# A change to a kernel

A Trainium2 kernel in raw Bass. Each change is traced through the code before it is run; then its result is given, and at the end why.

## The inputs

From the reference program:

~~~python
D_MODEL = 1024
BATCH = 1
SEQ = 512
DEPTH = 2
MIX_WIDTH = D_MODEL
ATTN_HEAD_DIM = 128
ATTN_HEADS = (MIX_WIDTH // 2) // ATTN_HEAD_DIM
ATTN_WIDTH = ATTN_HEADS * ATTN_HEAD_DIM
IDX_HEADS = 8
IDX_HEAD_DIM = 64
TOPK_MAX = 256
LRU_WIDTH = MIX_WIDTH - ATTN_WIDTH
LRU_BLOCKS = 8
LRU_BLOCK = LRU_WIDTH // LRU_BLOCKS
CONV_WIDTH = 4
LRU_C = 8.0
D_FF = 4 * D_MODEL
ROPE_THETA = 10000.0
Q_BLOCK = 128
LN_EPS = 1e-5
N_MOD = 6
SPLIT_SIZES = (ATTN_WIDTH, ATTN_WIDTH, ATTN_WIDTH,
               IDX_HEADS * IDX_HEAD_DIM, IDX_HEAD_DIM, IDX_HEADS,
               LRU_WIDTH, LRU_WIDTH)
IN_COLS = sum(SPLIT_SIZES)
kernel_name = "hymba_dsa_rglru_deepnorm_adaln"
~~~

The reference program's inputs, by name, type and shape:

~~~text
x: float32 [1, 512, 1024]
c: float32 [1, 1024]
positions: int32 [1, 512]
w_mod: float32 [2, 1024, 6144]
b_mod: float32 [2, 6144]
w_in: float32 [2, 1024, 3144]
conv_w: float32 [2, 4, 512]
conv_b: float32 [2, 512]
w_gate_a: float32 [2, 8, 64, 64]
b_gate_a: float32 [2, 512]
w_gate_x: float32 [2, 8, 64, 64]
b_gate_x: float32 [2, 512]
lru_lambda: float32 [2, 512]
g_attn_out: float32 [2, 512]
g_lru_out: float32 [2, 512]
w_out: float32 [2, 1024, 1024]
ln1_g: float32 [2, 1024]
ln1_b: float32 [2, 1024]
w_up: float32 [2, 1024, 4096]
w_down: float32 [2, 4096, 1024]
ln2_g: float32 [2, 1024]
ln2_b: float32 [2, 1024]
~~~

## The kernel

This version passes the check below. Parts that the changes do not touch are left out, as marked.

~~~python
import numpy as np
import concourse.bass as bass
from concourse import mybir
from contextlib import ExitStack
F32 = mybir.dt.float32
F32R = mybir.dt.float32r
I32 = mybir.dt.int32
ALU = mybir.AluOpType
ACT = mybir.ActivationFunctionType
AX_X = mybir.AxisListType.X
P = 128
DEPTH, D, T, DFF = 2, 1024, 512, 4096
DK = D // P
TT = T // P
HEADS, DH = 4, 128
IDX_HEADS, IDX_DH = 8, 64
TOPK = min(256, T // 4)
AW = HEADS * DH
LW = D - AW
LT = LW // P
CONV = 4
LRU_C = 8.0
LN_EPS = 1e-5
ALPHA = (2.0 * DEPTH) ** 0.25
THETA = 10000.0
SCALE = DH ** -0.5
BIG = 3.0e38
TAKEN = -3.4e38
MASKED = 2.0 ** 100
COL = {}
_at = 0
for _name, _n in (("q", AW), ("k", AW), ("v", AW), ("qi", IDX_HEADS * IDX_DH), ("kiwi", IDX_DH + IDX_HEADS),
                  ("xr", LW), ("yg", LW)):
    COL[_name] = _at
    _at += _n
KIWI = IDX_DH + IDX_HEADS
PRE = ["qi", "xr", "v", "k", "q", "yg", "out0", "out1"]
CHUNK = ["up0", "up1", "down0", "down1"]
NC = DFF // D
PAIRS = 4
GROUPS = len(PRE) + NC * len(CHUNK)
OUT_ORDER = [4, 5, 6, 7, 0, 1, 2, 3]
# ... lines 43 to 49 stand in the diff
for _name, _n in (("b_mod", 6 * DK), ("conv_w", CONV * LT), ("conv_b", LT), ("b_gate_a", LT), ("b_gate_x", LT),
                  ("lru_lambda", LT), ("g_attn_out", HEADS), ("g_lru_out", LT), ("ln1_g", DK), ("ln1_b", DK),
                  ("ln2_g", DK), ("ln2_b", DK)):
    VEC[_name] = (_at, _n)
    _at += _n
NV = _at
MODS_NEXT = 2 * DK
MODS_LATE = 4 * DK
NEXT_PAIRS, LATE_PAIRS, MOD_PAIRS = DK, 2 * DK, 3 * DK
FIRST_STAGES = DK // 2
MOD_ROWS = LATE_PAIRS // 2
QUAD = 32
QUADS = P // QUAD
UNITS = [(i, h) for i in range(TT) for h in range(HEADS)]
SCORE_BANKS = (5, 6, 4)
def score_bank(u):
    return SCORE_BANKS[u % len(SCORE_BANKS)]
IDX = [(i, h) for i in range(1, TT) for h in range(IDX_HEADS)]
_pre = {b: [n + str(b) for n in PRE[:6]] for b in range(4)}
for _b in (0, 1):
    _pre[_b] += [f"o{i}" for i in range(TT) if i % 2 == _b]
for _b in (2, 3):
    _pre[_b] += [f"pt{u}" for u in range(len(UNITS)) if u % 2 == _b - 2]
for _b in range(4):
    _pre[_b] += [f"out0{_b}"]
_pre[4] = (["kiwi", "wi"] + [f"vt{m}" for m in range(HEADS)] + [f"gr{m}" for m in range(LT)] +
# ... lines 76 to 85 left out
def uses_before(b, name, l, c=None):
    per = len(_pre[b]) + NC * len(_chunk[b]) + len(_post[b])
    if c is not None:
        return l * per + c * len(_chunk[b]) + (len(_pre[b]) + _chunk[b].index(name) + 1)
    if name in _post[b]:
        return l * per + (len(_pre[b]) + NC * len(_chunk[b]) + _post[b].index(name) + 1)
    return l * per + (_pre[b].index(name) + 1)
# ... lines 93 to 103 left out
def trunk_kernel(nc, A, out):
    ctx = ExitStack()
    with ctx:
# ... lines 107 to 149 left out
        xr_at = place(4 * LT * (T + CONV - 1))
        xr = sb("xr", [P, LT, T + CONV - 1], F32, xr_at)
# ... lines 152 to 156 left out
        xc = sb("xc", [P, LT, T], F32, xc_at)
        first_mod = [sb(f"first_mod{n}", [P, DK, 2 * P], F32, at) for n, at in enumerate(
# ... lines 159 to 211 left out
        banks = [ctx.enter_context(nc.psum_tensor(f"bank{b}", [P, T], F32)) for b in range(8)]
# ... lines 213 to 220 left out
        lo_turn = sem("lo_turn")
# ... lines 222 to 236 left out
        conv_done, lru_exp, lru_m, lru_sqrt, lru_out = (sem(n) for n in ("conv_done", "lru_exp", "lru_m", "lru_sqrt", "lru_out"))
# ... lines 238 to 257 left out
        class Chain:
            def __init__(self, eng, s):
                self.eng, self.s, self.n = eng, s, 0
            def __call__(self, ins):
                ins.then_inc(self.s, 1)
                self.n += 1
            def settle(self):
                if self.n:
                    self.eng.wait_ge(self.s, self.n)
# ... lines 267 to 278 left out
        def vcol(name, j=0, n=1, src=vec):
            at, _ = VEC[name]
            return vec[:, at + j:at + j + n]
# ... lines 282 to 299 left out
        def _(sp):
            def load_pair(src, l, name, p, c=None):
                g = group_at(name, l, c)
                sp.wait_ge(lo_split, g * PAIRS + (p + 1))
                sp.sem_inc(loads_begun, 1)
                sp.dma_start(raw[:, p, :, :], src).then_inc(raw_in[p], 16)
# ... lines 306 to 316 left out
            def layer(l):
                for name in PRE[:6]:
# ... lines 319 to 321 left out
                    if name == "qi":
                        sp.wait_ge(full_s[7], uses_before(7, "out13", l))
                        sp.wait_ge(mod_used, 4)
                        sp.sem_inc(loads_begun, 1)
                        sp.dma_start(kiwi_raw[:, :, :], A["w_in"][l, :, COL["kiwi"]:COL["kiwi"] + KIWI]
                                     .rearrange("(k p) n -> p k n", p=P)).then_inc(kiwi_in, 16)
                for j, name in enumerate(PRE[6:]):
# ... lines 329 to 356 left out
        def _(pool):
# ... lines 358 to 363 left out
                pool.dma_start(xs[:, :, s * 2 * P:(s + 1) * 2 * P], A["x"][0, :, s * 2 * P:(s + 1) * 2 * P]
                               .rearrange("(n p) d -> p n d", p=P)).then_inc(x_in[s], 16)
            for s in range(FIRST_STAGES):
                load_stage(s)
            gp.memset(causal[:, :], 0.0).then_inc(p_const, 1)
            pool.wait_ge(p_const, 3)
            last_block = causal[:, (TT - 1) * P:]
            gp.affine_select(out=last_block, in_=last_block, compare_op=ALU.is_ge, fill=-BIG, base=0,
                             pattern=[[-1, P]], channel_multiplier=1).then_inc(p_const, 1)
            gp.memset(ones_d[:, :], 1.0 / D).then_inc(p_const, 1)
            gp.memset(blk[:, :, :, :], 0.0).then_inc(p_const, 1)
            gp.memset(eps[:, :], LN_EPS).then_inc(p_const, 1)
            pool.wait_ge(p_const, 7)
            def layer(l):
                pool.wait_ge(full_s[7], uses_before(7, "out13", l))
                for g, name in enumerate(("w_gate_a", "w_gate_x")):
                    for par in range(2):
                        pool.dma_start(blk[64 * par:64 * par + 64, g, :, 64 * par:64 * par + 64],
                                       A[name][l, :, :, :].rearrange("(t two) c d -> two c t d", two=2)[par])\
                            .then_inc(gate_in, 16)
                def low_part(name, p):
                    g = group_at(name, l)
                    pool.wait_ge(lo_turn, l * len(POOL_LO) * PAIRS + POOL_LO.index(name) * PAIRS + (p + 1))
                    pool.wait_ge(hi_split, g * PAIRS + (p + 1))
                    pool.wait_ge(lo_split, g * PAIRS + (PAIRS + p))
# ... lines 389 to 395 stand in the diff
                                   .rearrange("(k p) n -> p k n", p=P)).then_inc(mod_in[n % MR], 16)
                    for name, p in lows_after.get(n, ()):
                        low_part(name, p)
                    if n == LATE_PAIRS - 5:
                        for m in range(LT):
                            pool.wait_ge(decay_done, l * LT + (m + 1))
                            if m >= 2:
                                pool.wait_ge(lru_m, l * LT + (m - 1))
                            gp.tensor_tensor(lru_a2[:, m % 2, :], lru_a[:, m, :], lru_a[:, m, :], ALU.mult).then_inc(lru_squared, 1)
                    if n == LATE_PAIRS - 2:
                        pool.wait_ge(lru_out, l * LT + LT)
                        low_part(*lows[11])
                def next_loads(c):
                    for n in range(2):
                        pool.wait_ge(mod_used, l * MOD_PAIRS + c * 2 + (NEXT_PAIRS + LATE_PAIRS + n + 1 - MR))
                        pool.dma_start(mod_raw[:, n, :, :], A["w_mod"][l + 1, :, bass.ds(c * T + 2 * n * P, 2 * P)]
                                       .rearrange("(k p) n -> p k n", p=P)).then_inc(mod_in[n], 16)
                def sums(at):
                    for m in range(1, DK - 1):
                        pool.wait_ge(ln_sq_s, at * DK + (m + 1))
                        if m > 1:
                            pool.wait_ge(ln_q_s, at * (DK - 2) + (1 + m))
                        gp.tensor_tensor(ln_q[:, :], ln_q[:, :], ln_sq[:, m % 2, :], ALU.add).then_inc(ln_q_s, 1)
                if l < DEPTH - 1:
                    next_loads(0)
                sums(l * 2)
                if l < DEPTH - 1:
                    with pool.Fori(0, NC - 1) as c:
                        next_loads(c + 1)
                sums(l * 2 + 1)
            layers(pool, layer)
            for k, n in enumerate(RIGHT_ORDER):
                y = ys[:, n, T:2 * T]
                pool.wait_ge(y_scaled, k + 1)
                gp.tensor_tensor(y, y, b_last[:, T:2 * T], ALU.add).then_inc(y_right, 1)
        @block.tensor
        def _(pe):
            mm = nc.tensor.matmul
            def turn(dst, src, idn):
                return nc.tensor.transpose(dst, src, idn)
# ... lines 436 to 489 left out
            def group(name, l, hi, lo, ready, c=None, order=range(DK), mods_before=None, spaced=False, between=None):
# ... lines 491 to 500 left out
                for upto, steps in parts:
                    for n, (p, s, m) in enumerate(steps):
# ... lines 503 to 556 left out
            def spread(b, name, l, src):
                pe.wait_ge(free_s[b], uses_before(b, name, l))
                for t in range(TT):
                    last = mm(banks[b][:, t * P:(t + 1) * P], src[:, t:t + 1].broadcast_to([P, P]), ident[:, :], start=True, stop=True)
# ... lines 561 to 573 left out
            def last_norm(l, n):
                def add(col, src, first=False, stop=False):
                    for t in range(TT):
                        last = mm(banks[4][:, col + t:col + t + 1], src[:, t * P:(t + 1) * P], ones_d[:, 0:1],
# ... lines 578 to 597 left out
            def layer_norm(l, tail, n):
                def add(col, src, first=False, stop=False):
                    for t in range(TT):
                        last = mm(banks[4][:, col + t:col + t + 1], src[:, t * P:(t + 1) * P], ones_d[:, 0:1],
# ... lines 602 to 618 left out
                keep_busy(LN_FILL)
            def layer(l):
                def turn_mods():
                    pe.wait_ge(mod_rows_s, l + 1)
                    pe.sem_inc(turns_begun, 1)
# ... lines 624 to 666 left out
                group("xr", l, a_high, a_low, nothing, between={
# ... lines 668 to 678 left out
                def gate_pair(m):
                    def run():
                        pe.wait_ge(gate_in, l * 64 + 64)
                        pe.wait_ge(conv_done, l * LT + (m + 1))
                        for g, (b, name) in enumerate(((4, f"gr{m}"), (5, f"gi{m}"))):
                            pe.wait_ge(free_s[b], uses_before(b, name, l))
                            mm(banks[b][:, :], blk[:, g, m, :], xc[:, m, :], start=True, stop=True).then_inc(full_s[b], 1)
# ... lines 686 to 699 left out
                def turned(u):
                    i, h = UNITS[u]
                    b = 2 + u % 2
                    pe.wait_ge(free_s[score_bank(u)], uses_before(score_bank(u), f"s{u}", l) + 1)
                    pe.wait_ge(free_s[b], uses_before(b, f"pt{u}", l))
                    for j in range(i + 1):
                        last = turn(banks[b][:, j * P:(j + 1) * P], probs[:, u % 3, j * P:(j + 1) * P], ident[:, :])
                    last.then_inc(full_s[b], 1)
                def values(u):
                    i, h = UNITS[u]
                    b = i % 2
                    pe.wait_ge(free_s[2 + u % 2], uses_before(2 + u % 2, f"pt{u}", l) + 1)
                    if h == 0:
                        pe.wait_ge(free_s[b], uses_before(b, f"o{i}", l))
                    for j in range(i + 1):
                        last = mm(banks[b][:, h * DH:(h + 1) * DH], probs_t[:, u % 2, j * P:(j + 1) * P],
                                  v[:, j, h * DH:(h + 1) * DH], start=(j == 0), stop=(j == i))
                    last.then_inc(full_s[b] if h == HEADS - 1 else pv_done, 1)
                def lru_sums():
                    pe.wait_ge(sq_added, l * (LT - 1) + (LT - 1))
                    pe.wait_ge(free_s[4], uses_before(4, "lms", l))
                    for t in range(TT):
                        last = mm(banks[4][:, t:t + 1], sq_l[:, 0, t * P:(t + 1) * P], ones_d[:, 0:1], start=True, stop=True)
                    last.then_inc(full_s[4], 1)
                late_mod(l, 12)
                pe.wait_ge(rope_done, l * 13 + 13)
# ... lines 726 to 740 stand in the diff
                        b = 5 + i % 2
                        pe.wait_ge(root_diag_s, l * TT + (i + 1))
                        pe.wait_ge(free_s[b], uses_before(b, f"at{i}", l))
                        for h in range(HEADS):
                            last = mm(banks[b][:, h * P:(h + 1) * P], an[:, i, h * DH:(h + 1) * DH], root_diag[:, i % 2, :],
                                      start=True, stop=True)
                        last.then_inc(full_s[b], 1)
                    return run
                late_mod(l, 14)
                turn_tile(0)()
                turn_tile(1)()
                pe.wait_ge(roots_ready, l * 3 + 1)
                spread(4, "lrb", l, mix_root[:, 0:TT])
                late_mod(l, 15)
                group("out0", l, mix_hi, mix_lo, mix_ready(l * (5 * DK)), order=OUT_ORDER, between={10: turn_tile(2), 12: turn_tile(3)})
                turn_mods()
                group("out1", l, mix_hi, mix_lo, nothing, order=OUT_ORDER, mods_before=l * (NC + 1) + 2, spaced=True)
                layer_norm(l, "", l * 2 + 1)
                def chunk(l, c, last):
                    group("up0", l, a_high, a_low, a_ready(l * 2 * DK + DK), c)
                    group("up1", l, a_high, a_low, nothing, c)
                    group("down0", l, b_high, b_low, b_ready(l * (5 * DK) + DK + c * DK), c)
                    if l < DEPTH - 1:
                        pe.wait_ge(free_s[7], uses_before(7, "down13", l, c))
                        for n in range(2):
# ... lines 766 to 776 left out
        def _(act):
            af = nc.scalar.activation
            act.dma_start(c_rows[:, :], A["c"].rearrange("b (t p) -> (b t) p", p=P)).then_inc(p_in_c, 16)
            for name, (at, n) in VEC.items():
                src = A[name]
                if name == "conv_w":
                    src = src.rearrange("l j (t p) -> (j t) l p", p=P)
                else:
                    src = src.rearrange("l (t p) -> t l p", p=P)
                act.dma_start(stage[at:at + n, :, :], src).then_inc(p_in_b if name == "b_mod" else p_in_small, 16)
# ... lines 787 to 798 left out
            def lambdas():
# ... lines 800 to 803 left out
                af(spt[:, 0, :, :], spt[:, 0, :, :], ACT.Exp, scale=-1.0).then_inc(p_sin, 1)
            def split_hi(name, l, p, c=None):
# ... lines 806 to 818 left out
                for src, hi, _ in pair_views(name, p):
                    last = af(hi, src, ACT.Copy)
                last.then_inc(hi_split, 1)
            def a_tile(l, blk, kk):
# ... lines 823 to 826 left out
                if kk:
                    af(full[:, kk % 2, :], x[:, kk, :], ACT.Identity, bias=b, scale=g)
                af(a_hi[:, kk, :], x[:, kk, :], ACT.Identity, bias=b, scale=g).then_inc(a_hi_s, 1)
            def first_stage(s):
# ... lines 831 to 836 left out
                for kk in (2 * s, 2 * s + 1):
                    src, g, b = banks[5 + kk % 2][:, :], gains[:, 0, kk:kk + 1], gains[:, 1, kk:kk + 1]
                    act.wait_ge(x_turned, kk + 1)
                    act.wait_ge(a_lo_s, kk + 1)
                    af(full[:, kk % 2, :], src, ACT.Identity, bias=b, scale=g)
                    af(a_hi[:, kk, :], src, ACT.Identity, bias=b, scale=g).then_inc(a_hi_s, 1)
                for kk in (2 * s, 2 * s + 1):
                    af(x[:, kk, :], banks[5 + kk % 2][:, :], ACT.Copy, scale=ALPHA).then_inc(x_scaled, 1)
            def scale_residual(blk, tiles=range(DK)):
                for kk in tiles:
                    af(x[:, kk, :], x[:, kk, :], ACT.Identity, bias=gains[:, 4 * blk + 3, kk:kk + 1],
                       scale=gains[:, 4 * blk + 2, kk:kk + 1]).then_inc(x_scaled, 1)
# ... lines 849 to 863 left out
            def layer(l):
                if l == 0:
                    for s in range(FIRST_STAGES):
# ... lines 867 to 871 left out
                        if s == 2:
                            act.wait_ge(p_ang, 1)
                            for dst, src in ((sin_m, 0), (sin_i, 1), (cos_m, 2), (cos_i, 3)):
                                af(dst[:, :], ang[:, src, :], ACT.Sin).then_inc(p_sin, 1)
# ... lines 876 to 898 left out
                def rope_tile(name, dst, m, scale=1.0, half=64):
                    r = ring_of(name, m)
                    act.wait_ge(full_s[m], uses_before(m, f"{name}{m}", l) + 1)
                    af(dst, banks[m][:, :], ACT.Copy, scale=scale)
                    ring_free(name, m)
                    for at in range(0, P, 2 * half):
                        af(ring[at:at + half, r, :], banks[m][at + half:at + 2 * half, :], ACT.Copy, scale=scale)
                        last = af(ring[at + half:at + 2 * half, r, :], banks[m][at:at + half, :], ACT.Copy, scale=scale)
                    last.then_inc(free_s[m], 1)
                def qi_out():
                    half = IDX_DH // 2
                    for m in range(4):
                        r = ring_of("qi", m)
                        act.wait_ge(qi_cos, l * 4 + (m + 1))
                        ring_free("qi", m)
                        for at in range(0, P, 2 * half):
                            af(ring[at:at + half, r, :], banks[m][at + half:at + 2 * half, :], ACT.Copy)
                            last = af(ring[at + half:at + 2 * half, r, :], banks[m][at:at + half, :], ACT.Copy)
                        last.then_inc(free_s[m], 1)
                act.wait_ge(vec_ready, l + 1)
                slot(l, "xr", qi_out)
                ring_free("kiwi")
                ring_free("kiwi_swapped")
                act.wait_ge(full_s[4], uses_before(4, "kiwi", l) + 1)
                af(ring[0:KIWI, ring_of("kiwi"), :], banks[4][0:KIWI, :], ACT.Copy)
                af(ring[0:32, ring_of("kiwi_swapped"), :], banks[4][32:64, :], ACT.Copy)
                af(ring[32:64, ring_of("kiwi_swapped"), :], banks[4][0:32, :], ACT.Copy).then_inc(free_s[4], 1)
# ... lines 926 to 931 stand in the diff
                        act.wait_ge(a_lo_s, l * 2 * DK + (DK + 2))
                    for h in heads:
                        u = IDX.index((i, h))
                        b = 5 + u % 2
                        act.wait_ge(full_s[b], uses_before(b, f"idx{u}", l) + 1)
                        act.wait_ge(idx_acc, l * len(IDX) + (u + 1))
                        af(rel[:, u % 2, 0:(i + 1) * P], banks[b][:, 0:(i + 1) * P], ACT.Relu).then_inc(free_s[b], 1)
                split_hi("v", l, 0)
                act.wait_ge(full_s[4], uses_before(4, "wi", l) + 1)
                af(wi[:, :, :].rearrange("p t h -> p (t h)"), banks[4][:, 0:TT * IDX_HEADS], ACT.Copy,
                   scale=IDX_HEADS ** -0.5).then_inc(free_s[4], 1)
                def scale_some(n):
                    if l:
                        scale_residual(0, range(2 * n, 2 * n + 2))
                scale_some(0)
                split_hi("v", l, 1)
                scale_some(1)
                idx_relu(1, range(0, 4))
                split_hi("v", l, 2)
                scale_some(2)
                idx_relu(1, range(4, 8))
                scale_some(3)
                xr_out()
                split_hi("v", l, PAIRS - 1)
                def yg_out():
# ... lines 957 to 987 left out
                def gate_out(m):
                    for b, name, dst, bias in ((4, "gr", th, "b_gate_a"), (5, "gi", gi, "b_gate_x")):
                        act.wait_ge(full_s[b], uses_before(b, f"{name}{m}", l) + 1)
                        af(dst[:, m, :], banks[b][:, :], ACT.Sigmoid, bias=vcol(bias, m)).then_inc(free_s[b], 1)
# ... lines 992 to 1000 left out
                def decay(m):
                    act.wait_ge(free_s[4], uses_before(4, f"gr{m}", l) + 1)
                    af(lru_a[:, m, :], th[:, m, :], ACT.Exp, scale=neg_sp[:, m:m + 1]).then_inc(decay_done, 1)
                    act.wait_ge(decay_done, l * LT + (m + 1))
                    af(th[:, m, :], th[:, m, :], ACT.Tanh, scale=vcol("lru_lambda", m)).then_inc(lru_exp, 1)
# ... lines 1006 to 1017 left out
                def expo(u):
# ... lines 1019 to 1024 left out
                    af(probs[:, u % 3, 0:n], banks[b][:, 0:n], ACT.Exp, bias=negm[:, u:u + 1],
# ... lines 1026 to 1045 left out
                for u in range(len(UNITS)):
# ... lines 1047 to 1053 left out
                    if u in (6, 8, 10, 12):
                        m = u // 2 - 3
                        act.wait_ge(lru_out, l * LT + (m + 1))
                        af(sq_l[:, m, :], xc[:, m, :], ACT.Square).then_inc(sq_ready, 1)
# ... lines 1058 to 1060 left out
                def lru_high(m):
                    act.wait_ge(m_full, l * LT + (m + 2))
                    af(lru_hi[:, m, :], xc[:, m, :], ACT.Copy).then_inc(b_hi_s, 1)
                def attn_high(i):
                    b = 5 + i % 2
                    act.wait_ge(free_s[b], uses_before(b, f"at{i}", l) + 1)
                    af(attn_hi[:, :, i * P:(i + 1) * P], by_head(at_full[:, i % 2, :]), ACT.Copy).then_inc(b_hi_s, 1)
                lru_high(0)
                lru_high(1)
                mix_roots(l * 4 + 2, 2 * TT - 1, 2 * TT)
                lru_high(2)
                lru_high(3)
                for i in range(TT):
                    attn_high(i)
                act.wait_ge(mod_used, l * MOD_PAIRS + (NEXT_PAIRS + LATE_PAIRS))
                af(mod_rows[:, :], banks[7][:, :], ACT.Copy).then_inc(mod_rows_s, 1)
                def out_out(j):
                    def run():
                        ln_squares(l, l * 2, range(4 * j, 4 * j + 4), f"out{j}")
                    return run
                slot(l, "out1", out_out(0))
                split_hi("up0", l, 0, 0)
                split_hi("up0", l, 1, 0)
                out_out(1)()
                root(l * 4 + 3)
                act.wait_ge(gains_ready, l * 2 + 2)
                for kk in range(DK):
                    a_tile(l, 1, kk)
                    if kk == 1:
# ... lines 1090 to 1096 stand in the diff
                            act.wait_ge(ff_sq, l * (NC * DK) + c * DK + (2 + t + 1))
                            if t == 0:
                                act.wait_ge(full_s[7], uses_before(7, "up13", l, c))
                            af(b_hi[:, t, :], ffsq[:, t % 2, :], ACT.Copy).then_inc(b_hi_s, 1)
                        def run():
                            for m in range(4):
                                t = 4 * j + m
                                b = bank_set(f"up{j}") + m
                                act.wait_ge(full_s[b], uses_before(b, f"up{j}{m}", l, c) + 1)
                                act.wait_ge(ff_sq, l * (NC * DK) + c * DK + (t + 1))
                                af(relu[:, t % 2, :], banks[b][:, :], ACT.Relu).then_inc(free_s[b], 1)
                                if m:
                                    hi(t - 1)
                            hi(4 * j + 3)
                        return run
                    slot(l, "up1", hidden(0), c)
                    slot(l, "down0", hidden(1), c)
                    if not last:
                        slot(l, "down1", lambda: None, c)
                        slot(l, "up0", lambda: None, c + 1)
                    else:
                        base = l * 2 + 1
                        slot(l, "down1", lambda: ln_squares(l, base, range(4), "down0", c), c)
                        if l < DEPTH - 1:
                            split_hi("qi", l + 1, 0)
# ... lines 1122 to 1127 left out
            for n in RIGHT_ORDER:
                b = 4 + n
                act.wait_ge(y_turned[b], 1)
                af(banks[b][:, :], banks[b][:, :], ACT.Identity, bias=stat[:, 4, n:n + 1],
                   scale=stat[:, 3, n:n + 1]).then_inc(y_centred, 1)
        @block.vector
        def _(ve):
            v_ = nc.vector
            step = Chain(ve, dve_step)
            tt, ts, stt = v_.tensor_tensor, v_.tensor_scalar, v_.scalar_tensor_tensor
            for s in full_s + free_s + [m_full]:
                ve.sem_inc(s, 1)
            ve.sem_inc(lo_split, PAIRS)
            ve.sem_inc(pair_used, PAIRS - 1)
            ve.sem_inc(a_lo_s, 2)
            ve.sem_inc(ff_sq, 2)
            ve.sem_inc(idx_acc, 2)
            ve.sem_inc(ln_q_s, 2)
            ve.sem_inc(xn_ready, DK)
# ... lines 1147 to 1159 left out
            step(ts(csil_d[:, :], csil[:, :], float(D), None, ALU.mult))
            def lambdas():
# ... lines 1162 to 1165 left out
                step(ts(z, e, 2.0, None, ALU.add))
# ... lines 1167 to 1173 left out
                step(ts(s_, z2, 1.0 / 17, None, ALU.mult))
                for odd in range(15, 1, -2):
                    step.settle()
                    step(stt(s_, s_, 1.0 / odd, z2, ALU.add, ALU.mult))
                step.settle()
                step(stt(s_, s_, 1.0, z, ALU.add, ALU.mult))
                step(ts(lam, lam, -1.0, 0.0, ALU.mult, ALU.max))
                step.settle()
                step(stt(lam, s_, 2.0, lam, ALU.mult, ALU.add))
                step.settle()
                step(ts(lam, lam, LRU_C, None, ALU.mult))
# ... lines 1185 to 1189 left out
            def fold_gains(blk, shift, scale, g, b):
                G, B, RG, RB = (gains[:, 4 * blk + n, :] for n in range(4))
                step(ts(RG, g, ALPHA, None, ALU.mult))
                step(ts(RB, b, ALPHA, None, ALU.mult))
                step(stt(G, scale, 1.0, g, ALU.add, ALU.mult))
                step(stt(B, scale, 1.0, b, ALU.add, ALU.mult))
                step.settle()
                tt(B, B, shift, ALU.add).then_inc(gains_ready, 1)
            def weigh(tiles):
                step(ts(tiles[:, 0, :], tiles[:, 0, :], csil_d[:, 0:1], None, ALU.mult))
                for kk in range(1, DK):
                    step.settle()
                    ins = stt(tiles[:, 0, :], tiles[:, kk, :], csil_d[:, kk:kk + 1], tiles[:, 0, :], ALU.mult, ALU.add)
                    if kk == DK - 1:
                        ins.then_inc(mod_sum, 1)
                    else:
                        step(ins)
            def angles_turns():
# ... lines 1208 to 1210 left out
                for n in range(2):
                    step(ts(ang[:, n, :], posf[:, :], freq[:, n:n + 1], None, ALU.mult))
                step.settle()
                for n in range(2):
                    step(ts(ang[:, 2 + n, :], ang[:, n, :], 1.0 / (2 * np.pi), ROUND, ALU.mult, ALU.add))
                step.settle()
                for n in range(2):
                    step(ts(ang[:, 2 + n, :], ang[:, 2 + n, :], -ROUND, None, ALU.add))
            def angles_reduced():
                for part in TWO_PI:
                    step.settle()
                    for n in range(2):
                        step(stt(ang[:, n, :], ang[:, 2 + n, :], -part, ang[:, n, :], ALU.mult, ALU.add))
                step.settle()
                for n in range(2):
                    step(ts(ang[:, n, :], ang[:, n, :], PI_IN, -PI_IN, ALU.min, ALU.max))
                step.settle()
                for n in range(2):
                    step(stt(ang[:, 2 + n, :], ang[:, n, :], -1.0, ang[:, n, :], ALU.mult, ALU.min))
                step.settle()
                for n in range(2):
                    step(ts(ang[:, 2 + n, :], ang[:, 2 + n, :], float(np.pi / 2), None, ALU.add))
                step.settle()
                ve.sem_inc(p_ang, 1)
            def split_lo(name, l, p, c=None):
# ... lines 1236 to 1239 left out
                for src, hi, lo in pair_views(name, p):
                    last = tt(lo, src, hi.bitcast(F32), ALU.subtract)
# ... lines 1242 to 1247 left out
            def first_full(l, blk):
# ... lines 1249 to 1251 left out
                step(ts(full[:, 0, :], x[:, 0, :], g, b, ALU.mult, ALU.add))
# ... lines 1253 to 1266 left out
            def norms_done(count):
                ve.wait_ge(xn_ready, count)
                ve.sem_inc(free_s[4], 1)
                ve.sem_inc(free_s[5], 1)
# ... lines 1271 to 1273 left out
            def first_stage(s):
# ... lines 1275 to 1279 left out
                stt(gains[:, 0, 2 * s:2 * s + 2], banks[4][:, col + 2:col + 4], 1.0,
# ... lines 1281 to 1284 left out
            def ln_stats(l, tail, n):
# ... lines 1286 to 1292 left out
                ts(stat[:, 2, :], stat[:, 2, :], 0.0, LN_EPS, ALU.max, ALU.add).then_inc(var_done, 1)
# ... lines 1294 to 1299 left out
            def residual(l, name, m, gate, c=None):
                b = bank_set(name) + m % 4
                ve.wait_ge(full_s[b], uses_before(b, f"{name}{m % 4}", l, c) + 1)
                stt(x[:, m, :], banks[b][:, :], mods[:, gate * DK + m:gate * DK + m + 1], x[:, m, :],
                    ALU.mult, ALU.add).then_inc(free_s[b], 1)
            def ln_sum(l, name, m, c=None):
# ... lines 1306 to 1309 left out
                else:
                    step.settle()
                    ins = tt(ln_s[:, :], ln_s[:, :], x[:, m, :], ALU.add)
                    if m == (DK - 2 if name == "down1" and l == DEPTH - 1 else DK - 1):
                        ins.then_inc(ln_s_s, 1)
                    else:
                        step(ins)
# ... lines 1317 to 1324 left out
            def layer(l):
                if l == 0:
# ... lines 1327 to 1334 left out
                    ve.sem_inc(mods_out, 1)
                    ve.sem_inc(gains_ready, 1)
# ... lines 1337 to 1340 left out
                step(v_.memset(xr[:, :, 0:CONV - 1], 0.0))
# ... lines 1342 to 1345 left out
                step(ts(neg_sp[:, :], vcol("lru_lambda", 0, LT), -1.0, None, ALU.mult))
                step.settle()
                ve.sem_inc(vec_ready, 1)
# ... lines 1349 to 1370 left out
                slot(l, "xr", (none, none, qi_out))
# ... lines 1372 to 1378 left out
                def idx_add(i, heads):
                    if (i, heads[0]) == IDX[0]:
                        ve.wait_ge(free_s[4], uses_before(4, "wi", l) + 1)
                    for h in heads:
# ... lines 1383 to 1388 left out
                        stt(acc_of(i), rel[:, u % 2, 0:n], wi[:, i, h:h + 1],
                            acc_of(i) if h else causal[:, (TT - 1 - i) * P:TT * P], ALU.mult, ALU.add).then_inc(idx_acc, 1)
                rounds = [0]
                per = TOPK // 8
                def topk(upto):
                    for r in range(rounds[0], upto):
                        i = 1 + r // per
                        if r % per == 0:
                            ve.wait_ge(idx_acc, l * len(IDX) + (2 + i * IDX_HEADS))
                            ve.sem_inc(dve_step, 1)
                            step.n += 1
                        step.settle()
                        step(v_.max(best[:, :], acc_of(i)))
                        step.settle()
                        step(v_.match_replace(acc_of(i), best[:, :], acc_of(i), TAKEN))
                        if r % per == per - 1:
                            step.settle()
                            ts(mask_of(i), acc_of(i), TAKEN, -MASKED, ALU.not_equal, ALU.mult).then_inc(mask_ready, 1)
                    rounds[0] = max(rounds[0], upto)
                def masks():
                    ve.wait_ge(conv_done, l * LT + LT)
                    step(v_.tensor_copy(ident_r[:, :], ident[:, :]))
                    step.settle()
                    ts(mask_0[:, :], causal[:, (TT - 1) * P:], -BIG, -MASKED, ALU.is_equal, ALU.mult).then_inc(mask_ready, 1)
                def conv(m):
# ... lines 1414 to 1431 stand in the diff
                split_lo("v", l, 2)
                idx_add(1, range(4, 8))
                split_lo("v", l, 3)
                for j in range(3):
                    idx_add(2, range(2 * j, 2 * j + 2))
                    topk(2 * j + 2)
                    if j == 1:
                        split_lo("k", l, 0)
                idx_add(2, range(6, 8))
                conv(0)
                split_lo("k", l, 1)
                idx_add(3, range(0, 2))
                conv(1)
                idx_add(3, range(2, 4))
                topk(8)
                split_lo("k", l, 2)
                idx_add(3, range(4, 6))
                conv(2)
                idx_add(3, range(6, 8))
                conv(3)
                masks()
                split_lo("k", l, 3)
                for p, rounds_ in enumerate((13, 17, 21, 25)):
                    ve.sem_inc(lo_turn, 1)
                    topk(rounds_)
                def lru_gated(m):
                    ve.wait_ge(free_s[5], uses_before(5, f"gi{m}", l) + 1)
                    ve.wait_ge(conv_done, l * LT + (m + 1))
                    step(tt(xc[:, m, :], xc[:, m, :], gi[:, m, :], ALU.mult))
                def lru_input(m):
                    ve.wait_ge(lru_exp, l * LT + (m + 1))
                    ve.wait_ge(lru_squared, l * LT + (m + 1))
                    stt(th[:, m, :], lru_a2[:, m % 2, :], 1.0, th[:, m, :], ALU.add, ALU.mult).then_inc(lru_m, 1)
                def lru_scan(m):
                    step.settle()
                    ve.wait_ge(lru_sqrt, l * LT + (m + 1))
                    step(tt(th[:, m, :], th[:, m, :], xc[:, m, :], ALU.mult))
                    step.settle()
                    step(v_.tensor_tensor_scan(gi[:, m, :], lru_a[:, m, :], th[:, m, :], 0.0, ALU.mult, ALU.add))
                def lru_gelu(m):
                    step.settle()
                    ve.wait_ge(free_s[m], uses_before(m, f"yg{m}", l) + 1)
                    tt(xc[:, m, :], gi[:, m, :], yg[:, m, :], ALU.mult).then_inc(lru_out, 1)
                def k_out():
                    for m in range(HEADS):
                        rope("k", m, k[:, m, :], cos_m, sin_m)
# ... lines 1478 to 1497 stand in the diff
                    i, h = UNITS[u]
                    b = score_bank(u)
                    ve.wait_ge(full_s[b], uses_before(b, f"s{u}", l) + 1)
                    v_.reduce_max(negm[:, u:u + 1], banks[b][:, 0:(i + 1) * P], AX_X, negate=True).then_inc(attn_max, 1)
                def attn_tile(i):
                    b, us = i % 2, slice(i * HEADS, (i + 1) * HEADS)
                    for u in (i * HEADS + 2, i * HEADS + 3):
                        ve.wait_ge(free_s[score_bank(u)], uses_before(score_bank(u), f"s{u}", l) + 1)
                    step(v_.reciprocal(rinv[:, us], rsum[:, us]))
                    ve.wait_ge(full_s[b], uses_before(b, f"o{i}", l) + 1)
                    step.settle()
                    tt(by_head(an[:, i, :]), by_head(banks[b][:, :]), rinv[:, us].unsqueeze(2).broadcast_to([P, HEADS, DH]),
                       ALU.mult).then_inc(free_s[b], 1)
                row_max(0)
# ... lines 1512 to 1518 stand in the diff
                        lru_scan(u // 2 - 2)
                    if u in (5, 7, 9, 11):
                        lru_gelu((u - 5) // 2)
                    if u in (9, 11, 13):
                        m = (u - 7) // 2
                        ve.wait_ge(sq_ready, l * LT + (m + 1))
                        if m > 1:
                            ve.wait_ge(sq_added, l * (LT - 1) + (m - 1))
                        tt(sq_l[:, 0, :], sq_l[:, 0, :], sq_l[:, m, :], ALU.add).then_inc(sq_added, 1)
                    if u in (6, 10, 14):
                        attn_tile((u - 6) // HEADS)
                def mix_vars(n):
                    if n == 1:
                        ve.wait_ge(full_s[4], uses_before(4, "lms", l) + 1)
                        step(ts(mix_var[:, 0:TT], banks[4][:, 0:TT], D / LW, LN_EPS, ALU.mult, ALU.add))
                        ve.wait_ge(attn_sq, l * TT + (TT - 1))
                        step(ts(mix_var[:, TT:2 * TT - 1], attn_ss[:, 0:TT - 1], 1.0 / AW, LN_EPS, ALU.mult, ALU.add))
                        step.settle()
                        ve.sem_inc(free_s[4], 1)
                        ve.sem_inc(var_done, 1)
                    else:
                        ve.wait_ge(attn_sq, l * TT + TT)
                        ts(mix_var[:, 2 * TT - 1:2 * TT], attn_ss[:, TT - 1:TT], 1.0 / AW, LN_EPS,
                           ALU.mult, ALU.add).then_inc(var_done, 1)
                def mix_recips(n, lo, hi):
# ... lines 1544 to 1546 left out
                def token_diag(i):
                    if i >= 2:
                        ve.wait_ge(full_s[5 + i % 2], uses_before(5 + i % 2, f"at{i - 2}", l) + 1)
                    ts(root_diag[:, i % 2, :], ident[:, :], mix_root[:, TT + i:TT + i + 1], None, ALU.mult).then_inc(root_diag_s, 1)
                def lru_merge(m):
                    ve.wait_ge(full_s[4], uses_before(4, "lrb", l) + 1)
                    stt(xc[:, m, :], xc[:, m, :], vcol("g_lru_out", m), banks[4][:, :], ALU.mult, ALU.mult).then_inc(m_full, 1)
                def lru_low(m):
                    ve.wait_ge(b_hi_s, l * (5 * DK) + (m + 1))
                    tt(lru_lo[:, m, :], xc[:, m, :], lru_hi[:, m, :].bitcast(F32), ALU.subtract).then_inc(b_lo_s, 1)
                def attn_merge(i):
# ... lines 1558 to 1561 left out
                    tt(by_head(at_full[:, i % 2, :]), by_head(banks[b][:, :]),
                       vcol("g_attn_out", 0, HEADS).unsqueeze(2).broadcast_to([P, HEADS, P]), ALU.mult).then_inc(free_s[b], 1)
# ... lines 1564 to 1572 left out
                ve.sem_inc(roots_ready, 1)
# ... lines 1574 to 1581 left out
                ve.sem_inc(free_s[4], 1)
# ... lines 1583 to 1596 left out
                def late_mods():
# ... lines 1598 to 1603 left out
                    for gate in (2, 5):
                        step(ts(mods[:, gate * DK:(gate + 1) * DK], mods[:, gate * DK:(gate + 1) * DK], 1.0, None, ALU.add))
                    fold_gains(1, mods[:, 3 * DK:4 * DK], mods[:, 4 * DK:5 * DK], vcol("ln1_g", 0, DK), vcol("ln1_b", 0, DK))
# ... lines 1607 to 1619 left out
                def chunk(l, c, last):
# ... lines 1621 to 1665 left out
                    else:
                        slot(l, "down0", (*early, hidden(1)), c)
                        slot(l, "down1", (none, none, down_first), c)
                        if l < DEPTH - 1:
                            ve.wait_ge(mods_out, (l + 1) * (NC + 1) + 1)
                            next_gains(l + 1, vcol("ln2_g", 0, DK), vcol("ln2_b", 0, DK))
# ... lines 1672 to 1687 left out
            ts(stat[:, 2, :], stat[:, 2, :], 0.0, LN_EPS, ALU.max, ALU.add).then_inc(var_done, 1)
            ve.wait_ge(gb_in, 32)
            def left_centre(n):
                ve.wait_ge(y_turned[n], 1)
                step(stt(banks[n][:, :], banks[n][:, :], stat[:, 0, n:n + 1], g_last[:, 0:T], ALU.subtract, ALU.mult))
            def left_scale(n):
                step.settle()
                stt(ys[:, n, 0:T], banks[n][:, :], stat[:, 3, n:n + 1], b_last[:, 0:T], ALU.mult, ALU.add).then_inc(y_left, 1)
# ... lines 1696 to 1703 left out
            stt(stat[:, 4, :], stat[:, 0, :], -1.0, stat[:, 3, :], ALU.mult, ALU.mult).then_inc(y_rooted, 1)
# ... lines 1705 to 1713 left out
INS = ["x", "c", "positions", "w_mod", "b_mod", "w_in", "conv_w", "conv_b", "w_gate_a", "b_gate_a", "w_gate_x",
       "b_gate_x", "lru_lambda", "g_attn_out", "g_lru_out", "w_out", "ln1_g", "ln1_b", "w_up", "w_down", "ln2_g", "ln2_b"]
def rope_frequencies():
    out = np.zeros((P, 2), np.float32)
    for col, (dim, per) in enumerate(((DH, 64), (IDX_DH, 32))):
        inv = np.float32(THETA) ** (-np.arange(0, dim, 2, dtype=np.float32) / np.float32(dim))
        p = np.arange(P)
        out[:, col] = inv[p % per] * np.where(p % (2 * per) < per, -1, 1)
# ... lines 1722 to 1735 left out
~~~

## The check

Each version is built for the chip and then run in the instruction-level simulator with its race detector on. The run must end, and the outputs must be finite and agree with the reference within bounds. A version can fail by a data race, a semaphore race, a deadlock, NaN or inf, wrong values, a read of memory that it has not written, or a refusal by the build. The simulator fills memory that was never written with NaN and refuses most reads of bytes that still belong to an earlier tile.

## Change 1, to the kernel above

~~~diff
--- before.py
+++ after.py
@@ -43,7 +43,7 @@
 HALF = DK * 4 // 2
 RIGHT_ORDER = [1, 2, 3, 0]
 MR = 2
-LN_FILL = 14
+LN_FILL = 10
 POOL_LO = ("q", "yg", "out0")
 VEC = {}
 _at = 0
@@ -389,7 +389,7 @@
                     gp.tensor_tensor(w_lo[:, p, :, :], raw[:, p, :, :], w_hi[:, p, :, :].bitcast(F32), ALU.subtract)\
                         .then_inc(lo_split, 1)
                 lows = [(name, p) for name in POOL_LO for p in range(PAIRS)]
-                lows_after = {7: lows[0:1], 8: lows[1:3], 9: lows[3:5], 10: lows[5:7], 11: lows[7:9], 12: lows[9:11]}
+                lows_after = {7: lows[0:1], 8: lows[1:3], 9: lows[3:5], 10: lows[5:7], 11: lows[7:8], 12: lows[8:11]}
                 for n in range(LATE_PAIRS):
                     pool.wait_ge(mod_used, l * MOD_PAIRS + (NEXT_PAIRS + n + 1 - MR))
                     pool.dma_start(mod_raw[:, n % MR, :, :], A["w_mod"][l, :, (MODS_NEXT + 2 * n) * P:(MODS_NEXT + 2 * n + 2) * P]
@@ -726,15 +726,15 @@
                 for u in range(len(SCORE_BANKS)):
                     scores(u)
                 for u in range(len(UNITS)):
-                    if u == 1:
+                    if u == 6:
                         late_mod(l, 13)
                     if u >= 1 and u + 2 < len(UNITS):
                         scores(u + 2)
                     if u == 15:
                         lru_sums()
+                    turned(u)
                     if u >= 1:
                         values(u - 1)
-                    turned(u)
                 values(len(UNITS) - 1)
                 def turn_tile(i):
                     def run():
@@ -926,6 +926,8 @@
                 def xr_out():
                     for m in range(LT):
                         act.wait_ge(full_s[m], uses_before(m, f"xr{m}", l) + 1)
+                        af(xc[:, m, :], banks[m][:, :], ACT.Identity, bias=vcol("conv_b", m),
+                           scale=vcol("conv_w", (CONV - 1) * LT + m))
                         af(xr[:, m, CONV - 1:], banks[m][:, :], ACT.Copy).then_inc(free_s[m], 1)
                 def idx_relu(i, heads=range(IDX_HEADS)):
                     if (i, heads[0]) == IDX[0]:
@@ -1090,7 +1092,8 @@
                         split_hi("up0", l, 2, 0)
                     if kk == 3:
                         split_hi("up0", l, 3, 0)
-                scale_residual(1)
+                    if kk >= DK // 2:
+                        scale_residual(1, range(2 * kk - DK, 2 * kk - DK + 2))
                 def chunk(l, c, last):
                     def hidden(j):
                         def hi(t):
@@ -1414,18 +1417,14 @@
                     if m == 0:
                         step.settle()
                     ve.wait_ge(free_s[m], uses_before(m, f"xr{m}", l) + 1)
-                    for j in range(CONV):
-                        w = vcol("conv_w", j * LT + m)
-                        src = xr[:, m, j:j + T]
-                        if j == 0:
-                            step(ts(xc[:, m, :], src, w, vcol("conv_b", m), ALU.mult, ALU.add))
+                    for j in range(CONV - 1):
+                        if j:
+                            step.settle()
+                        ins = stt(xc[:, m, :], xr[:, m, j:j + T], vcol("conv_w", j * LT + m), xc[:, m, :], ALU.mult, ALU.add)
+                        if j == CONV - 2:
+                            ins.then_inc(conv_done, 1)
                         else:
-                            step.settle()
-                            ins = stt(xc[:, m, :], src, w, xc[:, m, :], ALU.mult, ALU.add)
-                            if j == CONV - 1:
-                                ins.then_inc(conv_done, 1)
-                            else:
-                                step(ins)
+                            step(ins)
                 split_lo("v", l, 0)
                 split_lo("v", l, 1)
                 idx_add(1, range(0, 4))
@@ -1478,20 +1477,21 @@
                 def q_out():
                     for m in range(HEADS):
                         rope("q", m, q[:, m, :], cos_m, sin_m)
-                topk(26)
+                ve.sem_inc(lo_turn, 1)
+                topk(34)
                 k_out()
-                for p, rounds_ in enumerate((29, 32, 34, 36)):
+                for rounds_ in (37, 40):
                     ve.sem_inc(lo_turn, 1)
                     topk(rounds_)
                 q_out()
                 ve.sem_inc(lo_turn, 1)
-                topk(39)
+                topk(43)
                 lru_input(0)
                 lru_input(1)
-                topk(40)
+                topk(44)
                 lru_input(2)
                 lru_input(3)
-                for rounds_ in (42, 44, 45):
+                for rounds_ in (46, 47, 48):
                     ve.sem_inc(lo_turn, 1)
                     topk(rounds_)
                 def row_max(u):
@@ -1512,7 +1512,6 @@
                 for u in range(len(UNITS)):
                     if u + 1 < len(UNITS):
                         row_max(u + 1)
-                    topk(min(45 + u + 1, 3 * per))
                     if 1 <= u < 1 + LT:
                         lru_gated(u - 1)
                     if u in (4, 6, 8, 10):
~~~

### Trace

1. Hunks in order.
 - `LN_FILL` goes from 14 to 10.
 - Pool's `lows_after` moves `lows[8]` from key 11 to key 12.
 - PE moves `late_mod(l, 13)` from u == 1 to u == 6 and issues `turned(u)` before `values(u - 1)` (banks 2, 3, 0, 1; `probs`, `probs_t`).
 - ACT `xr_out` gains an Identity from `banks[m]` to `xc[:, m, :]`.
 - ACT spreads `scale_residual(1)` over kk 4 to 7.
 - DVE `conv` drops tap 3 and runs taps 0 to 2 onto `xc`.
 - DVE re-times `topk` and the `lo_turn` increments.
 - DVE drops the `topk` call from the unit loop.

2. `LN_FILL`. It is used in `keep_busy(LN_FILL)` at the end of `layer_norm`. The body of `keep_busy` is left out. The printed use is only a filler count, and nothing printed waits on that count.

3. `lows_after`. `lows` has 3 × 4 = 12 entries. The new map covers 0, 1-2, 3-4, 5-6, 7, 8-10, which is entries 0 to 10, each once and in order. Entry 11 follows at n == `LATE_PAIRS - 2` = 14 through `low_part(*lows[11])`. With DK = 8, `LATE_PAIRS` = 16. Pool therefore still runs 12 `low_part` calls a layer, and moving entry 8 loses nothing.

4. What each call demands: `pool.wait_ge(lo_turn, l * len(POOL_LO) * PAIRS + POOL_LO.index(name) * PAIRS + (p + 1))`. In layer 0, q needs 1..4, yg needs 5..8, and out0 needs 9..12. In layer 1 the range is 13..24. The last call of layer 0, out0 pair 3, needs `lo_turn` >= 12.

5. `late_mod(l, 13)` at u == 6. Pool loads n = 13 only after `lows_after[12]`, which now ends with `lows[10]` and needs `lo_turn` 11. Does DVE reach that many increments before PE's u = 6 is required? All DVE increments precede `row_max(0)`, so they do not depend on the unit loop. Pool's n = 15 load needs `late_mod` 13 done, and that is consumed by `late_mod(l, 15)` after the loop. Pool's wait at n = 14 for `lru_out` reaching 4 is met at DVE u = 11, whose `row_max(12)` needs `scores(12)`, issued by PE at u = 10, beyond u = 6. No cycle is made by the move itself.

6. `turned` before `values`. `turned(u)` waits for `pt{u}`'s bank, that is, for the evacuation of `pt{u-2}`, and for the exponent of unit u. `scores(u)` was issued at iteration u - 2, or in the opening three. `values(u - 2)` was issued at iteration u - 1, still ahead of `turned(u)`, so a copy into `probs_t[:, u % 2]` that needs `values(u - 2)` can proceed. At u = 0 there is no values call; at u = 1 `turned(1)` then `values(0)`; at u = 15 `turned(15)`, `values(14)`, then `values(15)` after the loop. The line that keeps order is the wait `uses_before(2 + u % 2, f"pt{u}", l) + 1` in `values`. The copy's own waits are left out.

7. New write of `xc` by ACT. `xc[:, m, :]` gets `conv_b + w[3] * bank`. `xr[:, m, 3:]` holds the bank and tap 3 reads `xr[:, m, 3:3+T]`, so the tap-3 term equals this product. `vcol("conv_w", 3 * LT + m)` stays inside CONV·LT columns. ACT has waited for `vec_ready`. DVE's `conv(m)` waits `free_s[m]`, incremented by the later `af` on the same strict FIFO queue, so the earlier Identity is covered. Taps 0 to 2 then add, with `conv_done` on j == 2 and `settle` between taps: one increment per m, as before. Who else holds the bytes at `xc_at`? The addresses are left out, so aliasing with staging buffers at the earlier write time cannot be settled here. The previous layer's last `xc` readers, `lru_high` and `lru_low`, feed out0 through `lru_hi` and `lru_lo`, which the next layer's input depends on.

8. `scale_residual` spread. kk = 4 scales tiles 0, 1; 5 scales 2, 3; 6 scales 4, 5; 7 scales 6, 7. Each tile is scaled after its own `a_tile` on ACT, and all eight are scaled once, so `x_scaled` counts agree. DVE's `first_full` reads `x[:, 0, :]`; the `a_tile` waits that separate it are left out, though `full` is a ring of two and tile 2 cannot refill slot 0 safely before the tile 0 subtraction.

9. `topk` totals. `TOPK` = min(256, 128) = 128 and `per` = 16, so 48 rounds. The calls now run 2, 4, 6, 8, 13, 17, 21, 25, 34, 37, 40, 43, 44, 46, 47, 48. All 48 rounds occur, and `mask_ready` fires at rounds 15, 31 and 47. Dropping the in-loop call loses no round, and all `idx_add` precede round 16.

10. `lo_turn` increments. Before the change: `enumerate((13, 17, 21, 25))` gives 4, `enumerate((29, 32, 34, 36))` gives 4, the single one after `q_out()` gives 1, and `(42, 44, 45)` gives 3. The total is 12, equal to the 12 of step 4. After: the untouched (13, 17, 21, 25) gives 4; the new `ve.sem_inc(lo_turn, 1)` before `topk(34)` makes 5; `for rounds_ in (37, 40)` makes 6 and 7; after `q_out()` 8; `(46, 47, 48)` makes 9, 10, 11. The total is 11.

11. Could another increment cover the gap? The printed increments before matched the stride of 12 exactly, and the diff adds no other. Lines 1478 to 1497 are all visible, so nothing hides among them. An unseen extra would have made the passing version run ahead of its stride.

12. Follow layer 0. Pool passes entries 0 to 10 with `lo_turn` 11. At n = 14 it gets `lru_out` = 4, then enters `low_part("out0", 3)` and waits for 12. `lo_turn` stays at 11 until DVE starts layer 1's `lo_turn` lines. DVE gets there only through `residual(l, "out0", ...)`, which waits for `full_s` of the out0 banks. PE's `group("out0", ...)` needs the low half of pair 3, which Pool alone writes. Pool waits for DVE, DVE for PE, PE for Pool. Pool also never loads n = 15, so `late_mod(l, 15)`, issued before out0, stalls PE even earlier.

13. Could DVE's out1 `split_lo` raise `lo_split` in place of Pool's increment and show a semaphore race first? The waits in `split_lo` are left out. PE is already stopped at `late_mod(l, 15)` by the absent mod load, so that would not free the ring. Pool itself waits on `lo_turn`, which only DVE raises.

14. Weighing. The missing twelfth turn is certain on every schedule and stops layer 0. The `xc` aliasing of step 7 is only possible and undecidable here. The forecast is a hang with Pool at `lo_turn` >= 12, PE at `late_mod(l, 15)`, and ACT and DVE behind them.

Verdict before the run: it deadlocks (chance of passing: 4 in 100).

### Result

The version deadlocked.

~~~text
DeadlockException: Deadlock detected!
simulate(): machine quiescent with 41 timeline(s) still parked — deadlock:
  core 0 I-2433: parked on SemWait { wait: SyncWait { sync_type: semaphore, id: 128, ant_name: Some("mod_in1"), wait_mode: sem_ge_imm, wait_value: Some(128), wait_reg: None }, receive_overhead_ns: 29 }
  core 0 I-252: parked on SemWait { wait: SyncWait { sync_type: semaphore, id: 124, ant_name: Some("lo_split"), wait_mode: sem_ge_imm, wait_value: Some(32), wait_reg: None }, receive_overhead_ns: 0 }
  core 0 I-6701: parked on SemWait { wait: SyncWait { sync_type: semaphore, id: 113, ant_name: Some("bank_free5"), wait_mode: sem_ge_imm, wait_value: Some(25), wait_reg: None }, receive_overhead_ns: 8 }
[cut]
~~~

## Trying a fix

Steps 10 and 12 found this. `lo_split` 32 fits SP's load of out1 pair 3 (7 × 4 + 4), held by out0 pair 3; `mod_in1` 128 is likely the n = 15 load. The list is cut. A twelfth `lo_turn` belongs with out0's turns, after both `lru_input` pairs.

~~~diff
--- before.py
+++ after.py
@@ -1492,5 +1492,5 @@
                 lru_input(2)
                 lru_input(3)
-                for rounds_ in (46, 47, 48):
+                for rounds_ in (45, 46, 47, 48):
                     ve.sem_inc(lo_turn, 1)
                     topk(rounds_)
~~~

The loop now gives turns 9 to 12, so each layer raises `lo_turn` by 12 and layer 1 starts on its stride. `lru_input` needs Pool only past entry 7, which turn 8 releases. `topk` still ends at round 48. What remains is a fault that the hang hid, such as ACT's early `xc` write meeting an alias at left-out addresses, or a left-out wait around the spread residual scaling. Those look less likely than a pass. Chance of passing: 85 in 100.

The patched version passed the check.

The pass confirms that a twelfth `lo_turn` a layer ends the hang. The patch cures the fault: turns 9 to 12 now serve out0's four pairs, and only one turn and one stop inside `topk` are added, so nothing of the change is given up. The loop `(37, 40)` might have taken the turn instead, but that was not run. The tie to n = 15 rests on left-out waits. The other hunks were not tested alone, and the patched version was not run on a chip.

## Why change 1 failed

A turn semaphore that is never reset must rise in each layer by at least the stride in its waiter's formula, where every turn of the stride is waited for and no earlier layer left a surplus, or the waiter runs short; a larger rise would hand out later turns early. Pool's `low_part` sets that stride at `l * len(POOL_LO) * PAIRS`, and until the change DVE's increments summed to it. A chip would hang as well, since no instruction that can still run supplies the missing count: DVE's next `lo_turn` increments are in layer 1, which it cannot reach. The Trainium skill's page "Debugging Trainium Hangs" lists unsatisfiable semaphore waits as a cause.

The trace in hindsight. Steps 4, 10 and 12 decided it, and they hold: the demand, the recount of the supply and the chain that stops layer 0.

Steps 2, 5, 6, 7, 8, 12 and 13 rested partly on left-out lines: the body of `keep_busy`, the copy into `probs_t`, the addresses at `xc_at`, the waits in `a_tile`, those in `group` and `late_mod`, and those in `split_lo`. Step 11's claim that no unseen increment exists was an inference, which the deadlock bears out.

The doubt over `xc` aliasing concerns lines that stand in the patched version too, so the simulator found no fault there; for a chip it stays open.

To carry over. When a change re-times the increments that hand out turns on a semaphore, sum the increments from the start up to the end of each layer and compare the total with the highest value waited for in that layer, here 12 for `lo_turn` in layer 0. Check too that no increment stands behind work that needs the waiter to have gone on.
